# A change to a kernel

A Trainium2 kernel in Tile. Each change is traced through the code before it is run; then its result is given, and at the end why.

## The inputs

From the reference program:

~~~python
D_MODEL = 1024
BATCH = 1
SEQ = 1024
DEPTH = 2
HEAD_DIM = 64
N_HEADS_TOTAL = D_MODEL // HEAD_DIM
N_MEM_HEADS = 4
N_MIX_HEADS = N_HEADS_TOTAL - N_MEM_HEADS
D_MIX = N_MIX_HEADS * HEAD_DIM
D_MEMQ = N_MEM_HEADS * HEAD_DIM
MEM_TOKENS = 256
D_FF = 2816
CONV_WIDTH = 3
ROPE_THETA = 10000.0
Q_BLOCK = 128
DILATED_BRANCHES = ((128, 1), (512, 4), (2048, 16))
N_MIXERS = 2
N_A_LAYERS = (DEPTH + 1) // 2
N_B_LAYERS = DEPTH // 2
FOX_IN = 3 * D_MIX + N_MIX_HEADS + D_MEMQ
DIL_IN = 3 * D_MIX + D_MEMQ
NORM_EPS = 1e-6
NEG = -1e30
kernel_name = 'hybrid_fox_dilated_memory_convffn'
_drawn_inputs = setup_inputs
def setup_inputs(seed: int = 0) -> dict:
    key = jax.random.key(seed)
    ks = jax.random.split(key, 16)
    f32 = jnp.float32
    nrm = lambda k, shape, scale: jax.random.normal(k, shape, f32) * scale
    forget_bias_init = 3.0
    return {
        'x': nrm(ks[0], (BATCH, SEQ, D_MODEL), 1.0),
        'mem': nrm(ks[1], (BATCH, MEM_TOKENS, D_MODEL), 1.0),
        'norm_mix': 1.0 + nrm(ks[2], (DEPTH, D_MODEL), 0.1),
        'norm_mem': 1.0 + nrm(ks[3], (DEPTH, D_MODEL), 0.1),
        'norm_ffn': 1.0 + nrm(ks[4], (DEPTH, D_MODEL), 0.1),
        'w_in_fox': nrm(ks[5], (N_A_LAYERS, D_MODEL, FOX_IN), D_MODEL ** -0.5),
        'b_forget': forget_bias_init + nrm(ks[6], (N_A_LAYERS, N_MIX_HEADS), 0.5),
        'w_in_dil': nrm(ks[7], (N_B_LAYERS, D_MODEL, DIL_IN), D_MODEL ** -0.5),
        'w_mem_kv': nrm(ks[8], (DEPTH, D_MODEL, 2 * D_MEMQ), D_MODEL ** -0.5),
        'w_out': nrm(ks[9], (DEPTH, D_MODEL, D_MODEL), D_MODEL ** -0.5),
        'w_up': nrm(ks[10], (DEPTH, D_MODEL, 2 * D_FF), D_MODEL ** -0.5),
        'conv_w': nrm(ks[11], (DEPTH, CONV_WIDTH, 2 * D_FF), CONV_WIDTH ** -0.5),
        'conv_b': nrm(ks[12], (DEPTH, 2 * D_FF), 0.02),
        'w_down': nrm(ks[13], (DEPTH, D_FF, D_MODEL), D_FF ** -0.5),
        'norm_final': 1.0 + nrm(ks[14], (D_MODEL,), 0.1),
    }
def setup_inputs(seed=0):
    import zlib
    import numpy as np
    out = dict(_drawn_inputs(seed))
    spreads = {}
    factors = {'norm_mem': 4.923, 'conv_b': 2.773}
    for name, (base, spread) in spreads.items():
        noise = np.random.default_rng([zlib.crc32(name.encode()), seed]).standard_normal(out[name].shape)
        drawn = base * np.exp(spread * noise) if base else spread * noise
        out[name] = __import__('jax').numpy.asarray(drawn.astype(out[name].dtype))
    for name, factor in factors.items():
        out[name] = (out[name] * factor).astype(out[name].dtype)
    return out
~~~

## The kernel

This version passes the check below. Parts that the changes do not touch are left out, as marked.

~~~python
import itertools
import concourse.bass as bass
from concourse import mybir
from concourse._compat import with_exitstack
F32 = mybir.dt.float32
R32 = mybir.dt.float32r
BF16 = mybir.dt.bfloat16
AF = mybir.ActivationFunctionType
ALU = mybir.AluOpType
AX = mybir.AxisListType
P = 128
T = 1024
KD = 8
NT = T // P
HT = 512
MT = 256
NMIX = 12
NPAIR = NMIX // 2
FFC = 22
GROUPS = [4, 4, 4, 4, 2, 4]
EPS = 1e-6
WC = 512
BIG = 3.0e38
@with_exitstack
def trunk(ctx, tc, a, out):
    nc = tc.nc
    sb = ctx.enter_context(tc.tile_pool(name="sb", bufs=1))
    pp = ctx.enter_context(tc.tile_pool(name="ps", bufs=1, space=bass.MemoryType.PSUM))
    dram = ctx.enter_context(tc.tile_pool(name="dram", bufs=1, space=bass.MemoryType.DRAM))
    def big(name, dt=R32):
        return sb.tile([P, 8, 2 * P], dt, tag="v", name=name, bufs=3)
    def qk(name, dt=R32):
        return sb.tile([P, T], dt, tag="qk", name=name, bufs=10)
    def ptt(name, shape, dt=R32):
        return sb.tile(shape, dt, tag="pt", name=name, bufs=6)
    def yt(name):
        return sb.tile([P, T], F32, tag="P", name=name, bufs=3)
    def tab(name):
        return sb.tile([P, T], F32, tag="tab", name=name, bufs=3)
    def sqt(name, dt=F32):
        return sb.tile([P, HT], dt, tag="sq", name=name, bufs=5)
    def small(name, w=4, tag="m", bufs=8):
        return sb.tile([P, w], F32, tag=tag, name=name, bufs=bufs)
    PS = pp.tile([P, 8, HT], F32, name="PS")
    BANKS = {"s": (0, 1, 2), "tp": (3, 4), "p": (5, 6), "o": (7,)}
    rot = {}
    busy = set()
    def bank_of(key, ids):
        while True:
            rot[key] = rot.get(key, -1) + 1
            b = ids[rot[key] % len(ids)]
            if b not in busy:
                rot["last"] = b
                return PS[:, b, :]
    def bank(tag):
        return bank_of(tag, BANKS[tag])
    def psp():
        return bank("p")
    ident = sb.tile([P, P], F32, name="ident")
    ones = sb.tile([P, P], F32, name="ones")
    identb = sb.tile([P, P], BF16, name="identb")
    trim = sb.tile([P, P], BF16, name="trim")
    gains = sb.tile([P, 7, KD], F32, name="gains")
    mhalf = sb.tile([P, 4], F32, name="mhalf")
    nc.vector.memset(ones, 1.0)
    nc.vector.memset(mhalf, -0.5)
    warm = small("warm")
    nc.scalar.activation(warm, mhalf, AF.Square)
    nc.scalar.dma_start(gains, a["gains"])
    nc.scalar.dma_start(ident, a["c_ident"])
    nc.scalar.dma_start(identb, a["c_identb"])
    nc.scalar.dma_start(trim, a["c_trim"])
    o_scr = [[dram.tile([P, T], F32, name=f"oscr{l}_{c}") for c in range(KD)] for l in range(2)]
    h_scr = [[dram.tile([P, HT], F32, name=f"hscr{c}_{h}") for h in range(2)] for c in range(KD)]
    hf_scr = [[[dram.tile([P, HT], F32, name=f"hfscr{l}_{c}_{h}") for h in range(2)] for c in range(KD)]
              for l in range(2)]
    g_scr = [[dram.tile([P, T], F32, name=f"gscr{l}_{j}") for j in range(FFC)] for l in range(2)]
    c_scr = dram.tile([NMIX, T], F32, name="cscr")
    def move(dst, src):
        nc.sync.dma_start(dst.bitcast(F32) if dst.dtype == R32 else dst,
                          src.bitcast(F32) if src.dtype == R32 else src)
    def load_w(src, cols=1024, home=None):
        hi = home("whi", [P, 1024]) if home else sb.tile([P, 1024], R32, tag="whi", name="whi", bufs=3)
        lo = home("wlo", [P, 1024]) if home else sb.tile([P, 1024], R32, tag="wlo", name="wlo", bufs=3)
        if isinstance(src, list):
            ends = list(itertools.accumulate(x.shape[-1] for x in src))
            parts = [(x, slice(e - x.shape[-1], e)) for x, e in zip(src, ends)]
        else:
            if len(src.shape) == 3:
                src = src.rearrange("p k n -> p (k n)")
            ws = [slice(c0, min(cols, c0 + WC)) for c0 in range(0, cols, WC)]
            parts = [(src[:, w], w) for w in ws]
        for part, w in parts:
            n = w.stop - w.start
            raw = sb.tile([P, WC], F32, tag="wraw", name="wraw", bufs=4)
            nc.sync.dma_start(raw[:, :n], part)
            nc.scalar.copy(hi[:, w], raw[:, :n])
            nc.gpsimd.tensor_tensor(lo[:, w], raw[:, :n], hi[:, w].bitcast(F32), op=ALU.subtract)
        return hi, lo
    def x_tiles(half):
        return (sb.tile([P, KD, HT], R32, tag=f"xh{half}", name=f"xh{half}"),
                sb.tile([P, KD, HT], R32, tag=f"xl{half}", name=f"xl{half}"))
    def norm_rb(acc, psum, n=4):
        return list(norm_stages(acc, psum, n))[-1]
    def norm_stages(acc, psum, n=4):
        st = psum()
        for t in range(n):
            nc.tensor.matmul(st[:, t:t + 1], lhsT=acc[:, t * P:(t + 1) * P], rhs=ones[:, 0:1], start=True, stop=True)
        ms = small("nms")
        nc.vector.tensor_scalar(ms[:, :n], st[:, :n], 1.0 / T, EPS, op0=ALU.mult, op1=ALU.add)
        rs = small("nrs")
        nc.gpsimd.tensor_tensor(rs[:, :n], ms[:, :n], mhalf[:, :n], op=ALU.pow)
        dg = sqt("dg").rearrange("p (n q) -> p n q", n=4)
        nc.vector.tensor_tensor(dg[:, :n, :], ident.unsqueeze(1).to_broadcast([P, n, P]),
                                rs[:, :n].unsqueeze(2).to_broadcast([P, n, P]), op=ALU.mult)
        yield None
        rb = psum()
        nc.tensor.matmul(rb[:, :n * P], lhsT=ones, rhs=dg[:, :n, :], start=True, stop=True)
        yield rb
    def square_acc(acc, h, first, sq=None):
        w = h.shape[-1]
        if first:
            nc.scalar.activation(acc[:, :w], h, AF.Square)
            return
        sq = (sq or sqt)("sq")
        nc.scalar.activation(sq[:, :w], h, AF.Square)
        nc.vector.tensor_tensor(acc[:, :w], acc[:, :w], sq[:, :w], op=ALU.add)
    def norm_split(h_k, rb, gi, hi, lo):
        for k in range(KD):
            w = h_k(k).shape[-1]
            xn = sqt("xn")
            nc.vector.scalar_tensor_tensor(xn[:, :w], h_k(k), gains[:, gi, k:k + 1], rb[:, :w],
                                           op0=ALU.mult, op1=ALU.mult)
            nc.scalar.copy(hi(k), xn[:, :w])
            eng = nc.gpsimd if k % 2 else nc.vector
            eng.tensor_tensor(lo(k), xn[:, :w], hi(k).bitcast(F32), op=ALU.subtract)
    def mm3g(ps, whi, wlo, xhi, xlo, nk, cost=0, first=True, last=True):
        b = rot.get("last")
        busy.add(b)
        for k in range(nk):
            nc.tensor.matmul(ps, lhsT=whi(k), rhs=xhi(k), start=(first and k == 0), stop=False)
            nc.tensor.matmul(ps, lhsT=whi(k), rhs=xlo(k), start=False, stop=False)
            nc.tensor.matmul(ps, lhsT=wlo(k), rhs=xhi(k), start=False, stop=(last and k == nk - 1))
            yield 3 * cost
        busy.discard(b)
    def run(g):
        for _ in g:
            pass
    def mm3(*args):
        run(mm3g(*args))
    def cols(w, n=P):
        return lambda k: w[:, k * n:(k + 1) * n]
    def put_v(dst, ps):
        s = ps.rearrange("p (h d) -> p h d", h=2)
        f = dst.rearrange("p h (s d) -> p (h s) d", s=2)
        dh = f[:, 0::3, :]
        nc.scalar.copy(dh, s)
        nc.vector.tensor_tensor(f[:, 1:3, :], s, dh.bitcast(F32), op=ALU.subtract)
    def mem_norm(l):
        four = lambda t: t.rearrange("p (k t) -> p k t", k=4)
        mh = [four(qk(f"mh{i}") if l == 0 else ptt(f"mh{i}", [P, T])) for i in range(2)]
        ml = [four(sb.tile([P, T], R32, tag="tab", name=f"ml{i}", bufs=3)) for i in range(2)]
        macc = sqt("macc")
        def rows(k):
            t = sqt("mT").rearrange("p (k t) -> p k t", k=2)
            nc.sync.dma_start(t, a["memT"][:, k:k + 2, :])
            return t
        for k in range(0, KD, 2):
            t = rows(k)
            for x in range(2):
                square_acc(macc, t[:, x, :], k + x == 0)
        yield
        for rb in norm_stages(macc, psp, 2):
            yield
        mhk, mlk = (lambda k: mh[k // 4][:, k % 4, :]), (lambda k: ml[k // 4][:, k % 4, :])
        for k in range(0, KD, 2):
            t = rows(k)
            for x in range(2):
                nc.vector.scalar_tensor_tensor(t[:, x, :], t[:, x, :], gains[:, 3 * l + 1, k + x:k + x + 1], rb[:, :MT],
                                               op0=ALU.mult, op1=ALU.mult)
            hi, lo = (m[k // 4][:, k % 4:k % 4 + 2, :] for m in (mh, ml))
            nc.scalar.copy(hi, t)
            (nc.gpsimd if k % 4 else nc.vector).tensor_tensor(lo, t, hi.bitcast(F32), op=ALU.subtract)
        MEM[l] = mhk, mlk
    def mem_kv(l, mhk, mlk, kms, vm):
        for c in range(2):
            hi, lo = load_w(a["wkm"][l, c])
            ps = psp()
            mm3(ps[:, :MT], cols(hi), cols(lo), mhk, mlk, KD)
            t = sqt("kmn", R32).rearrange("p (x t) -> p x t", x=2)
            nc.scalar.copy(t[:, 0, :], ps[:, :MT])
            nc.vector.tensor_tensor(t[:, 1, :], ps[:, :MT], t[:, 0, :].bitcast(F32), op=ALU.subtract)
            for half in range(2):
                src = t[half * 64:half * 64 + 64, :, :]
                move(kms[c][0:64, :, half, :], src)
                move(kms[c][64:128, :, half, :], src)
            yield
        ps = [bank("s") for _ in range(2)]
        for i in range(2):
            hi, lo = load_w(a["wvm"][l, i])
            for t in range(2):
                ts_ = slice(t * P, (t + 1) * P)
                mm3(ps[t][:, :256], lambda k: mhk(4 * i + k)[:, ts_], lambda k: mlk(4 * i + k)[:, ts_],
                    cols(hi, 256), cols(lo, 256), 4, 0, i == 0, i == 1)
            yield
        for t in range(2):
            for pr in range(2):
                put_v(vm[:, t, 2 * pr:2 * pr + 2, :], ps[t][:, pr * P:(pr + 1) * P])
    X = [None, None]
    MEM = {}
    NEXT = []
    O = {}
    H = {}
    HC = {}
    PART = {}
    KORD = list(range(NPAIR - 2)) + [NPAIR, NPAIR + 1, NPAIR - 2, NPAIR - 1]
    def h_tiles(half):
        if half == 0:
            t = [big("h0", F32).rearrange("p a b -> p (a b)").rearrange("p (n t) -> p n t", n=4) for _ in range(2)]
            H[0] = lambda n: t[n // 4][:, n % 4, :]
            HC[0] = lambda c: t[c // 2][:, 2 * (c % 2):2 * (c % 2) + 2, :]
        else:
            t = big("h1", F32).rearrange("p a b -> p (a b)").rearrange("p (n t) -> p n t", n=4)
            u = [yt("h1").rearrange("p (n t) -> p n t", n=2) for _ in range(2)]
            H[1] = lambda n: t[:, n, :] if n < 4 else u[n // 2 - 2][:, n % 2, :]
            HC[1] = lambda c: t[:, 2 * c:2 * c + 2, :] if c < 2 else u[c - 2]
    def load_h(l, n, half, dst=None):
        nc.sync.dma_start((dst or H[half])(n), a["xT"][:, n, half * HT:half * HT + HT] if l == 0 else h_scr[n][half])
    def load_o(l, half):
        if (l, half) in O:
            return O[l, half]
        oh, ol = O[l, half] = x_tiles(half)
        for c in KORD[:-1]:
            raw = sqt("oraw")
            nc.sync.dma_start(raw, o_scr[l][c][:, half * HT:half * HT + HT])
            nc.scalar.copy(oh[:, c, :], raw)
            nc.gpsimd.tensor_tensor(ol[:, c, :], raw, oh[:, c, :].bitcast(F32), op=ALU.subtract)
        return oh, ol
    def residual(ps, n, half, src=None):
        nc.vector.tensor_tensor(H[half](n), (src or H[half])(n), ps, op=ALU.add)
    def x_split(half, rb, gi):
        X[half] = x_tiles(half)
        xh, xl = X[half]
        norm_split(H[half], rb, gi, lambda k: xh[:, k, :], lambda k: xl[:, k, :])
    def out_rest(l, half, acc, psum, order):
        oh, ol = O[l, half]
        late = None
        whole = [n for kind, n in order if kind == "c"]
        ws = {whole[0]: load_w(a["wo"][l, whole[0]])}
        wl = load_w(a["wol"][l])
        yield
        for i, (kind, n) in enumerate(order):
            if kind == "f":
                hi, lo, ks = *wl, [(NPAIR - 1, n)]
            else:
                m = whole.index(n) + 1
# ... lines 257 to 272 left out
    TS = {}
    def t_tile(i):
        if i < 4:
            t = sb.tile([P, 2, 4, HT], R32, tag=("xh0", "xl0", "xh1", "xl1")[i], name=f"t{i}")
            TS[i] = lambda x, c: t[:, x, 2 * c:2 * c + 2, :]
        else:
            us = []
            for u in range(4):
                tag, n = (("qk", 10), (("whi", "wlo")[u % 2], 3), (("whi", "wlo", "tab", "tab")[u], 3))[i - 4]
                us.append(sb.tile([P, T], R32, tag=tag, name=f"t{i}", bufs=n).rearrange("p (k t) -> p k t", k=2))
            TS[i] = lambda x, c: us[2 * x + c]
        return TS[i]
    def t_k(i, x):
        return lambda k: TS[i](x, k // 2)[:, k % 2, :]
    def quarter(r, h, c):
        return HC[h](2 * r + c)
    SUM = {}
    def t_sum(i, c, a0, a1, op, dst=None):
        SUM[i, c] = yt("tsum").rearrange("p (k t) -> p k t", k=2) if dst is None else dst
        nc.vector.tensor_tensor(SUM[i, c], a0, a1, op=op)
    def t_cast(i, c):
        t = TS[i] if i in TS else t_tile(i)
        nc.scalar.copy(t(0, c), SUM[i, c])
    def t_rest(i, c):
        nc.vector.tensor_tensor(TS[i](1, c), SUM[i, c], TS[i](0, c).bitcast(F32), op=ALU.subtract)
    def norm_in_place(l, half, rb, order):
        for k in order:
            nc.vector.scalar_tensor_tensor(H[half](k), H[half](k), gains[:, 3 * l + 2, k:k + 1], rb,
                                           op0=ALU.mult, op1=ALU.mult)
    RB = {}
    def up_x0(l):
        TS.clear()
        for c in range(2):
            norm_in_place(l, 0, RB[l], (2 * c, 2 * c + 1))
            SUM[0, c] = quarter(0, 0, c)
            t_cast(0, c)
        yield
        for c in range(2):
            t_rest(0, c)
            yield
        norm_in_place(l, 0, RB[l], (4, 5))
        for c in range(2):
            t_sum(1, c, quarter(1, 0, c), quarter(0, 0, c), ALU.subtract)
            t_cast(1, c)
            if c == 0:
                norm_in_place(l, 0, RB[l], (6, 7))
            yield
            t_rest(1, c)
            yield
    def attention_phase(l):
        with tc.manual_schedule(engines={mybir.EngineType.PE}):
            if l == 0:
                z = small("z", NT * NMIX, "z", 1).rearrange("p (t h) -> p t h", t=NT)
                bfb = small("bfb", NMIX, "bfb", 1)
                nc.scalar.dma_start(bfb, a["bf"])
            vts = {}
            def proj_v(g):
                wf = (l == 0 and g == 0)
                n = 268 if wf else 256
                kb = 3 if wf else 4
                hl, tiles = [], []
                def half_of(half):
                    if half == 0:
                        if wf:
                            hl.extend(load_w(a["wvf"][:, 3 * i:min(3 * i + 3, KD), :], cols=n * min(3, KD - 3 * i))
                                      for i in range(3))
                        else:
                            hl.extend(load_w(a[f"wv{l}"][g, i]) for i in range(2))
                        tiles.extend(big("vt").rearrange("p t (h d) -> p t h d", h=2) for _ in range(2))
                        vts[2 * g], vts[2 * g + 1] = tiles
                    xh, xl = X[half]
                    for tt in range(4):
                        t = 4 * half + tt
                        ts_ = slice(tt * P, tt * P + P)
                        ps = psp()
                        yield from mm3g(ps[:, :n], lambda k: xh[:, k, ts_], lambda k: xl[:, k, ts_],
                                        lambda k: hl[k // kb][0][:, (k % kb) * n:(k % kb) * n + n],
                                        lambda k: hl[k // kb][1][:, (k % kb) * n:(k % kb) * n + n], KD, 113)
                        if wf:
                            nc.vector.tensor_tensor(z[:, t, :], ps[:, 256:268], bfb, op=ALU.add)
                        for pr in range(2):
                            put_v(tiles[pr][:, t, :, :], ps[:, pr * P:(pr + 1) * P])
                return half_of(0), half_of(1)
            def proj_fm(hl, half, rope):
                hi, lo = hl
                hs = slice(half * HT, half * HT + HT)
                xh, xl = X[half]
                ps = psp()
                yield from mm3g(ps, cols(hi), cols(lo), lambda k: xh[:, k, :], lambda k: xl[:, k, :], KD, 216)
                if not rope:
                    return ps, nc.vector
                q, qr, qs = sqt("ropeq"), sqt("roper"), sqt("ropeqs")
                nc.scalar.copy(qr, ps)
                nc.vector.tensor_tensor(q, ps, ropec[:, hs], op=ALU.mult)
                for b in range(4):
                    nc.sync.dma_start(qs[32 * b:32 * b + 32, :], qr[32 * (b ^ 1):32 * (b ^ 1) + 32, :])
                nc.gpsimd.tensor_tensor(qs, qs, ropes[:, hs], op=ALU.mult)
                nc.vector.tensor_tensor(q, q, qs, op=ALU.add)
                return q, nc.gpsimd
            def proj_q(wi, half, dst, rope):
                if half == 0:
                    dst["w" + str(wi)] = load_w(a[f"wq{l}"][wi])
                    dst["q"] = qk("qa"), qk("qb")
                src, eng = yield from proj_fm(dst["w" + str(wi)], half, rope)
                hs = slice(half * HT, half * HT + HT)
                for i, t in enumerate(dst["q"]):
                    r, o = slice(64 * i, 64 * i + 64), slice(64 - 64 * i, 128 - 64 * i)
                    nc.scalar.copy(t[r, hs], src[r, :])
                    eng.tensor_tensor(t[o, hs], src[r, :], t[r, hs].bitcast(F32), op=ALU.subtract)
            def proj_k(wi, half, dst, rope):
                if half == 0:
                    dst["w" + str(wi)] = load_w(a[f"wq{l}"][wi])
                    dst["k"], dst["kl"] = (qk("ka"), qk("kb")), (qk("kla"), qk("klb"))
                src, eng = yield from proj_fm(dst["w" + str(wi)], half, rope)
                hs = slice(half * HT, half * HT + HT)
                for i, (t, u) in enumerate(zip(dst["k"], dst["kl"])):
                    r, o = slice(64 * i, 64 * i + 64), slice(64 - 64 * i, 128 - 64 * i)
                    nc.scalar.copy(t[r, hs], src[r, :])
                    move(t[o, hs], t[r, hs])
                    eng.tensor_tensor(u[r, hs], src[r, :], t[r, hs].bitcast(F32), op=ALU.subtract)
                    move(u[o, hs], u[r, hs])
            ops = {p: {} for p in range(NPAIR)}
            def pair_q(p, half):
                return proj_q(2 + 2 * p, half, ops[p], l == 1)
            def pair_k(p, half):
                return proj_k(3 + 2 * p, half, ops[p], l == 1)
            def scores(y, m, qst, kst, klt, i, nk, bias, tri):
                qs = slice(i * P, (i + 1) * P)
                npc = (nk + HT - 1) // HT
                for pc in range(npc):
                    c0, c1 = pc * HT, min(nk, pc * HT + HT)
                    s = bank("s")
                    mask = tri and pc == npc - 1
                    sw = s[:, :c1 - c0]
                    nc.tensor.matmul(sw, lhsT=qst[:, qs], rhs=kst[:, c0:c1], start=True, stop=False)
                    nc.tensor.matmul(sw, lhsT=qst[:, qs], rhs=klt[:, c0:c1], start=False, stop=not mask)
                    if mask:
                        nc.tensor.matmul(s[:, c1 - c0 - P:c1 - c0], lhsT=identb, rhs=trim, start=False, stop=True)
# ... lines 411 to 418 left out
            def transpose_p(y, j0, nj, ph, pl):
                tp = bank("tp").rearrange("p (j q) -> p j q", j=4)
                for jj in range(nj):
                    j = j0 + jj
                    nc.tensor.transpose(tp[:, jj, :], y[:, j * P:(j + 1) * P], ident)
                nc.scalar.copy(ph, tp[:, :nj, :])
                nc.vector.tensor_tensor(pl, tp[:, :nj, :], ph.bitcast(F32), op=ALU.subtract)
            def fold(o, odd, c, half):
                rows = slice(64, 128) if odd else slice(0, 64)
                other = slice(0, 64) if odd else slice(64, 128)
                t = sqt("fold")
                nc.scalar.copy(t[rows, :], o[other, :])
                nc.vector.tensor_tensor(t[rows, :], o[rows, :], t[rows, :], op=ALU.add)
                if c == NPAIR - 1:
                    oh, ol = load_o(l, half)
                    nc.scalar.copy(oh[rows, c, :], t[rows, :])
                    nc.vector.tensor_tensor(ol[rows, c, :], t[rows, :], oh[rows, c, :].bitcast(F32), op=ALU.subtract)
                    return
                nc.sync.dma_start(o_scr[l][c][rows, half * HT:half * HT + HT], t[rows, :])
            def new_m():
                return small("m")
            def mem_attn(qms, kms, vm, fill):
                ys, pts = {}, {}
                seq = [(c, hh, i) for c in range(2) for hh in range(2) for i in range(NT // 2)]
                D = 1
                for s in range(len(seq) + D + 1):
# ... lines 445 to 486 left out
                    fill.go(.3)
            def out_part(half, rows):
                oh, ol = load_o(l, half)
                if half == 0:
# ... lines 491 to 503 left out
            def out_last():
                acc = sqt("acc")
                order = [("c", 6)] + [("f", n) for n in range(6)] + [("c", 7)]
                yield from out_rest(l, 0, acc, lambda: bank_of("fin", (0, 1, 2)), order)
                for rb in norm_stages(acc, psp):
                    if rb is not None:
                        RB[l] = rb
                    yield
            def forget():
# ... lines 513 to 530 left out
                for half in range(2):
                    ps = psp()
                    nt = 4 * half + 4
                    for t in range(nt):
                        c0 = max(t * P - half * HT, 0)
                        g0 = half * HT + c0 - t * P
                        nc.tensor.matmul(ps[:NMIX, c0:HT], lhsT=lf[:, t * NMIX:(t + 1) * NMIX],
                                         rhs=cu[:, g0:g0 + HT - c0], start=(t == 0), stop=(t == nt - 1))
                    nc.scalar.copy(crow[:NMIX, half * HT:half * HT + HT], ps[:NMIX, :])
                nc.sync.dma_start(c_scr, crow[:NMIX, :])
            class Fill:
                def __init__(self):
                    self.q, self.now, self.credit, self.rate = [], 0, 0.0, 0.0
                def add(self, gen, cst, dl, early=-1000, name=None):
                    self.q.append([gen, cst, dl, early, name])
                def at(self, now):
                    self.now, cum, self.rate = now, 0.0, 0.0
                    for it in self.q:
                        if it[3] > now:
                            break
                        cum += it[1]
                        self.rate = max(self.rate, cum / max(it[2] - now, 0.5))
                    self.credit = min(self.credit, 0.0)
                def go(self, frac):
                    self.credit += self.rate * frac
                    while self.credit > 0 and self.q and self.q[0][3] <= self.now:
                        self.step()
                def step(self):
                    cst = next(self.q[0][0], None)
                    if cst is None:
                        self.q.pop(0)
                    else:
                        self.credit -= cst
                        self.q[0][1] -= cst
                def need(self, name):
                    while any(it[4] == name for it in self.q):
                        self.step()
                def drain(self):
                    while self.q:
                        self.step()
            def x_load(half):
                hs = slice(half * HT, half * HT + HT)
                xs = []
                for k in range(0, KD, 2):
                    t = yt("xT") if half and k < 4 else ptt("xT", [P, T], F32)
                    t = t.rearrange("p (k t) -> p k t", k=2)
                    xs.append(t)
                    for kk in range(2):
                        nc.sync.dma_start(t[:, kk, :], a["xT"][:, k + kk, hs])
                return xs
            def x_norm(half, xs):
                acc = sqt("xacc")
                for k in range(KD):
                    square_acc(acc, xs[k // 2][:, k % 2, :], k == 0,
                               lambda name: sb.tile([P, HT], F32, tag="v", name=name, bufs=3))
                yield
                for rb in norm_stages(acc, psp):
                    yield
                X[half] = x_tiles(half)
                xh, xl = X[half]
                norm_split(lambda k: xs[k // 2][:, k % 2, :], rb, 0, lambda k: xh[:, k, :], lambda k: xl[:, k, :])
            none = iter(())
            xn = [none, none]
            if l == 0:
                run(mem_norm(0))
                xn[0] = x_norm(0, x_load(0))
                next(xn[0])
            vk = big("vk").rearrange("p a b -> p (a b)")
            km = yt("km").bitcast(R32)
            kms = [k.rearrange("p (x h t) -> p x h t", x=2, h=2) for k in (vk[:, T:], km)]
            vm = vk[:, :T].rearrange("p (t h d) -> p t h d", t=2, h=4)
            nx = NEXT[0] if l else none
            for i, _ in enumerate(mem_kv(l, *MEM[l], kms, vm)):
                if i:
                    next(xn[0], None)
                next(nx, None)
            run(nx)
            qmd = [{}, {}]
            for half in range(2):
                if l == 0 and half == 0:
                    xn[1] = x_norm(1, x_load(1))
                    next(xn[1])
                for c in range(2):
                    run(proj_q(c, half, qmd[c], False))
                    next(xn[1], None)
                run(xn[1])
            qms = [d["q"] for d in qmd]
            if l == 1:
                ropec, ropes, toep = tab("ropec"), tab("ropes"), tab("toep")
                nc.sync.dma_start(ropec, a["c_ropec"])
                nc.sync.dma_start(ropes, a["c_ropes"])
                nc.sync.dma_start(toep, a["c_toep"])
            fill = Fill()
            QK, V, OP = 24 * 216, 96 * 113, 21 * 216
            v0 = proj_v(0)
# ... lines 626 to 635 left out
            else:
# ... lines 637 to 640 left out
                fill.add(v0[1], V, 6, name=("vb", 0))
            mem_attn(qms, kms, vm, fill)
            while len(fill.q) > l:
                fill.step()
# ... lines 645 to 656 left out
            fill.add(out_part(1, 4), 4 * OP, 98, 84, "o1")
            seq = [(p, hh, i) for p in range(NPAIR) for hh in range(2) for i in range(NT)]
            st = {}
            D = 2
            def emit_s(s):
# ... lines 662 to 675 left out
            def emit_t(s):
                p, hh, i = seq[s]
                y = st.pop(("y", s))
                iw = slice((i % 2) * P, (i % 2 + 1) * P)
                for jb in range(i // 4 + 1):
                    key = ("pt", s // 2, jb)
                    if key not in st:
                        st[key] = (ptt("pth", [P, 4, MT]), ptt("ptl", [P, 4, MT]))
                    ph, pl = st[key]
                    nj = min(4, i + 1 - 4 * jb)
                    transpose_p(y, 4 * jb, nj, ph[:, :nj, iw], pl[:, :nj, iw])
# ... lines 687 to 702 left out
            LAST = len(seq) - 5 + D + 1
# ... lines 704 to 740 left out
    def qk_set(name, shape):
        return qk(name)
    def ffn_phase(l):
        with tc.manual_schedule(engines={mybir.EngineType.PE}):
            ffn(l)
    def ffn(l):
        ALL = (5, 6, 7, 0, 3, 1, 4, 2)
        TURN = (4, 5, 6, 7, 0, 1, 2, 3)
        cw = small("cw", 2 * FFC * 4, "cw", 1).rearrange("p (c j) -> p c j", j=4)
        nc.sync.dma_start(cw, a["cw"][:, l])
        V, G = nc.vector, nc.gpsimd
        A, R = {}, {}
        sets = itertools.cycle([ptt] * 3 + [qk_set] * 3)
        two = lambda t: t.rearrange("p (q n) -> p q n", q=2)
        def w_set():
            home = next(sets)
            return two(home("ahi", [P, 1024])), two(home("alo", [P, 1024]))
        def w_raw(j):
            if j < 2:
                r0, r1 = two(tab("araw")), two(tab("araw"))
            else:
                r = big("araw", F32).rearrange("p a b -> p (a b)").rearrange("p (q n) -> p q n", q=4)
                r0, r1 = r[:, 0:2, :], r[:, 2:4, :]
            for t, m, r in ((r0[:, 0, :], 1, 1), (r1[:, 0, :], 1, 0), (r0[:, 1, :], 0, 0), (r1[:, 1, :], 0, 1)):
                nc.sync.dma_start(t, a["wu"][l, 2 * j + m, :, r * WC:r * WC + WC])
            R[j] = r0, r1
            A[j] = {}
        def w_split(j, part, eng):
            src, (hi, lo), ms = R[j, part]
            nc.scalar.copy(hi, src)
            eng.tensor_tensor(lo, src, hi.bitcast(F32), op=ALU.subtract)
        def w_alpha(j):
            r0, r1 = R[j]
            s = two(yt("asum") if j == 1 else tab("asum"))
            V.tensor_tensor(s, r0, r1, op=ALU.add)
            h, lo = w_set()
            A[j][2], A[j][5] = ((h[:, i, :], lo[:, i, :]) for i in range(2))
            return s, h, lo
        def w_beta(j):
            h, lo = w_set()
            A[j][4], A[j][3] = ((h[:, i, :], lo[:, i, :]) for i in range(2))
            return R[j][0], h, lo
        def w_delta(j):
            r0, r1 = R[j]
            for i in range(2):
                V.tensor_tensor(r1[:, i, :], r1[:, i, :], r0[:, 1 - i, :], op=ALU.subtract)
            h, lo = w_set()
            A[j][6], A[j][7] = ((h[:, i, :], lo[:, i, :]) for i in range(2))
            return r1, h, lo
        def w_gamma(j):
            r0, _ = R[j]
            V.tensor_tensor(r0[:, 1, :], r0[:, 1, :], r0[:, 0, :], op=ALU.add)
            h, lo = (sb.tile([P, WC], R32, tag="wraw", name="adia", bufs=4) for _ in range(2))
            A[j][1] = h, lo
            return r0[:, 1, :], h, lo
        def cast(o):
            nc.scalar.copy(o[1], o[0])
        def rest(o, eng):
            eng.tensor_tensor(o[2], o[0], o[1].bitcast(F32), op=ALU.subtract)
        def prep(j, fs, eng):
            for f in fs:
                o = f(j)
                cast(o)
                rest(o, eng)
        XI = {2: 0, 4: 1, 3: 2, 5: 3, 1: 4, 6: 5, 7: 6}
        S = {}
        def product(j, m, b):
            w, x = A[j][m], XI[m]
            mm3(PS[:, b, :], cols(w[0]), cols(w[1]), t_k(x, 0), t_k(x, 1), 4)
            S[j, m] = PS[:, b, :]
        def s_copy(j, m):
            S[j, "s", m] = sqt("s")
            nc.scalar.copy(S[j, "s", m], S[j, m])
        def s_diff(j):
            S[j, "d"] = sqt("d")
            G.tensor_tensor(S[j, "d"], S[j, "s", 3], S[j, "s", 2], op=ALU.subtract)
        def s_e(j):
            V.tensor_tensor(S[j, "d"], S[j, 1], S[j, "d"], op=ALU.add)
        def u21(j):
            V.tensor_tensor(S[j, 4], S[j, 4], S[j, "s", 2], op=ALU.add)
        def u12(j):
            V.tensor_tensor(S[j, 5], S[j, 5], S[j, "s", 3], op=ALU.add)
        def u22(j):
            V.tensor_tensor(S[j, 6], S[j, 6], S[j, "d"], op=ALU.add)
        def g_1(j):
            V.tensor_tensor(S[j, "s", 2], S[j, 4], S[j, "d"], op=ALU.add)
        def g_2(j):
            V.tensor_tensor(S[j, "s", 2], S[j, "s", 2], S[j, 5], op=ALU.subtract)
        def u11(j):
            V.tensor_tensor(S[j, 7], S[j, 7], S[j, "s", 2], op=ALU.add)
        CV = {}
        def conv_a(j, s, b):
            u = PS[:, b + 2 - 2 * s:b + 4 - 2 * s, :].rearrange("p a t -> p (a t)")
            w = lambda i: cw[:, 2 * j + s, i:i + 1]
            t = yt("cv")
            CV[j, s] = t, u, w
            nc.scalar.activation(t, u, AF.Identity, bias=w(3), scale=w(2))
        def conv_d(j, s, d):
            t, u, w = CV[j, s]
            V.scalar_tensor_tensor(t[:, d:], u[:, :T - d], w(2 - d), t[:, d:], op0=ALU.mult, op1=ALU.add)
        def silu(j):
            t = CV[j, 1][0]
            nc.scalar.activation(t, t, AF.Silu)
        def gated(j):
            v, g = CV[j, 0][0], CV[j, 1][0]
            G.tensor_tensor(v, v, g, op=ALU.mult)
            nc.sync.dma_start(g_scr[l][j], v)
        def whole(j, b):
            conv_a(j, 1, b)
            conv_d(j, 1, 1)
            conv_d(j, 1, 2)
            silu(j)
            conv_a(j, 0, b)
            conv_d(j, 0, 1)
            conv_d(j, 0, 2)
            gated(j)
        def s_less(j):
            S[j, "d"] = S[j, "s", 2]
            G.tensor_tensor(S[j, "d"], S[j, "s", 3], S[j, "s", 2], op=ALU.subtract)
        def g_0(j):
            S[j, "s", 2] = S[j, "s", 3]
        acc = sqt("acc")
# ... lines 863 to 1070 left out
        def g_split(k, half, t):
            raw = sqt("graw")
            nc.sync.dma_start(raw, g_scr[l][k][:, half * HT:half * HT + HT])
            nc.scalar.copy(t[:, 0, :], raw)
            nc.vector.tensor_tensor(t[:, 1, :], raw, t[:, 0, :].bitcast(F32), op=ALU.subtract)
            return t
        g1 = []
        def g1_tile(k):
            if k < 8:
                if k % 4 == 0:
                    g1.append(sb.tile([P, 4, 2, HT], R32, tag=("xh1", "xl1")[k // 4], name="g1"))
                return g1[k // 4][:, k % 4, :, :]
            two = lambda t: t.rearrange("p (x t) -> p x t", x=2)
            if k < 18:
                return two(qk("g1"))
            return two(sb.tile([P, T], R32, tag=("whi", "wlo")[k % 2], name="g1", bufs=3))
# ... lines 1087 to 1089 left out
        for gi, G in enumerate(GROUPS):
            b0, nb = base[gi], 8 // G
            gt = sb.tile([P, 4, 2, HT], R32, tag=("xh0", "xl0")[gi % 2], name="g0")
            for k in range(G):
                g_split(b0 + k, 0, gt[:, k, :, :])
            for b in range(G):
                hi, lo = load_w(a["wd"][l, b0 + b], home=ptt)
                for i in range(nb * G):
                    n, k = b * nb + i // G, i % G
                    w = slice(i * P, i * P + P)
                    first, end = (gi == 0 and k == 0), (gi == len(GROUPS) - 1 and k == G - 1)
                    nc.tensor.matmul(bks[n], lhsT=hi[:, w], rhs=gt[:, k, 0, :], start=first, stop=False)
                    nc.tensor.matmul(bks[n], lhsT=hi[:, w], rhs=gt[:, k, 1, :], start=False, stop=False)
                    nc.tensor.matmul(bks[n], lhsT=lo[:, w], rhs=gt[:, k, 0, :], start=False, stop=end)
            for k in range(G):
                G1.append(g_split(b0 + k, 1, g1_tile(b0 + k)))
            if gi == 4:
                h_tiles(0)
                for n in range(KD):
                    nc.sync.dma_start(H[0](n), hf_scr[l][n][0])
        def finish(n, half, ps, acc):
            residual(ps, n, half)
            square_acc(acc, H[half](n), n == 0)
            if l == 0:
                nc.sync.dma_start(h_scr[n][half], H[half](n))
        def after(half, acc):
            for rb in norm_stages(acc, psp if half else lambda: bank_of("after", (2, 3))):
                yield
            if l == 0:
                x_split(half, rb, 3)
                return
            for k in range(KD):
                nc.vector.scalar_tensor_tensor(H[half](k), H[half](k), gains[:, 6, k:k + 1], rb, op0=ALU.mult, op1=ALU.mult)
                nc.sync.dma_start(out[:, k, half * HT:half * HT + HT], H[half](k))
        acc = sqt("acc")
        for n in range(KD):
            finish(n, 0, bks[n], acc)
        nx = after(0, acc)
        acc = sqt("acc")
        mn = mem_norm(1) if l == 0 else iter(())
        rot["turn"] = -1
        for n in range(KD):
            ps = bank_of("turn", TURN)
            open_ = rot["last"]
            busy.add(open_)
            for b in range(0, len(GROUPS), 2):
                src = []
                for gi in (b, b + 1):
                    G = GROUPS[gi]
                    o = (n % (8 // G)) * G * P
                    src.append(a["wd"][l, base[gi] + n // (8 // G), :, o:o + G * P])
                hi, lo = load_w(src, home=ptt)
                for k in range(GROUPS[b] + GROUPS[b + 1]):
                    e = base[b] + k
                    w, g = slice(k * P, k * P + P), G1[e]
                    nc.tensor.matmul(ps, lhsT=hi[:, w], rhs=g[:, 0, :], start=(e == 0), stop=False)
                    nc.tensor.matmul(ps, lhsT=hi[:, w], rhs=g[:, 1, :], start=False, stop=False)
                    nc.tensor.matmul(ps, lhsT=lo[:, w], rhs=g[:, 0, :], start=False, stop=(e == FFC - 1))
                if (n, b) in ((0, 4), (1, 0), (1, 2)):
                    next(nx, None)
                if (n, b) in ((2, 4), (4, 2), (5, 0), (5, 2)):
                    next(mn, None)
                if (n, b) == (0, 0):
                    h_tiles(1)
                    for i in range(KD):
                        nc.sync.dma_start(H[1](i), hf_scr[l][i][1])
            busy.discard(open_)
            finish(n, 1, ps, acc)
        nx = after(1, acc)
        if l == 0:
            NEXT.append(nx)
        else:
            run(nx)
    for l in range(2):
        attention_phase(l)
        ffn_phase(l)
def _layouts(i):
# ... lines 1167 to 1170 left out
    def fm(w, n):
        return w.reshape(KD, P, n, P).transpose(2, 1, 0, 3).reshape(n, P, KD * P)
    def nat(w):
        n = w.shape[1]
        return w.reshape(2, 4, P, n).transpose(0, 2, 1, 3).reshape(2, P, 4 * n)
    r = {}
    r["xT"] = c(f["x"][0].T.reshape(KD, P, T).transpose(1, 0, 2))
    r["memT"] = c(f["mem"][0].T.reshape(KD, P, MT).transpose(1, 0, 2))
    for l, w in ((0, f["w_in_fox"][0]), (1, f["w_in_dil"][0])):
        q, k, v, qm = w[:, 0:768], w[:, 768:1536], w[:, 1536:2304], w[:, -256:]
# ... lines 1181 to 1187 left out
    kv = f["w_mem_kv"]
    r["wkm"] = c(np.stack([fm(kv[l][:, :256], 2) for l in range(2)], 0))
    r["wvm"] = c(np.stack([nat(kv[l][:, 256:]) for l in range(2)], 0))
    r["wo"] = c(np.stack([fm(f["w_out"][l], 8) for l in range(2)], 0))
# ... lines 1192 to 1226 left out
def kernel(**inputs):
# ... lines 1228 to 1233 left out
    for name, v in _layouts(inputs).items():
        arrays[f"in_{name}"] = v
        args[name] = nc.dram_tensor(f"in_{name}", v.shape, mybir.dt.from_np(v.dtype), kind="ExternalInput").ap()
    out = nc.dram_tensor("out_0", (P, KD, T), F32, kind="ExternalOutput").ap()
# ... lines 1238 to 1243 left out
~~~

## The check

Each version is built for the chip and then run in the instruction-level simulator with its race detector on. The run must end, and the outputs must be finite and agree with the reference within bounds. A version can fail by a data race, a semaphore race, a deadlock, NaN or inf, wrong values, a read of memory that it has not written, or a refusal by the build. The simulator fills memory that was never written with NaN and refuses most reads of bytes that still belong to an earlier tile. Tile gives a tile its slot at its first write; tiles of one tag take their slots in the order in which the code first writes them, while other ready work may be reordered; a deadlock over slots is found when the kernel is built. The race detector takes semaphore waits and drains, with what follows from them, as order. Queue order serves between TensorE's matmuls and transposes, except in the row-tile case below; on another engine it does not order a compute instruction's write after an earlier compute instruction's read, whatever the distance. It also counts as data races, when nothing orders them, two engines on one PSUM bank and 32-partition quadrant, reads included; two matmuls from different row tiles of one tiling mode into one bank and quadrant; and two Pool instructions in which different Q7 cores both read or both write the same 16 partitions, the cores being counted from each operand's start partition. A wait on an engine's compute instruction covers its earlier compute instructions. Most reads of SBUF or PSUM bytes last written under another tensor's name are refused, padding included.

## Change 1, to the kernel above

~~~diff
--- before.py
+++ after.py
@@ -100,15 +100,13 @@
     def x_tiles(half):
         return (sb.tile([P, KD, HT], R32, tag=f"xh{half}", name=f"xh{half}"),
                 sb.tile([P, KD, HT], R32, tag=f"xl{half}", name=f"xl{half}"))
-    def norm_rb(acc, psum, n=4):
-        return list(norm_stages(acc, psum, n))[-1]
-    def norm_stages(acc, psum, n=4):
+    def norm_stages(acc, psum, n=4, keep=None):
         st = psum()
         for t in range(n):
             nc.tensor.matmul(st[:, t:t + 1], lhsT=acc[:, t * P:(t + 1) * P], rhs=ones[:, 0:1], start=True, stop=True)
         ms = small("nms")
         nc.vector.tensor_scalar(ms[:, :n], st[:, :n], 1.0 / T, EPS, op0=ALU.mult, op1=ALU.add)
-        rs = small("nrs")
+        rs = keep if keep is not None else small("nrs")
         nc.gpsimd.tensor_tensor(rs[:, :n], ms[:, :n], mhalf[:, :n], op=ALU.pow)
         dg = sqt("dg").rearrange("p (n q) -> p n q", n=4)
         nc.vector.tensor_tensor(dg[:, :n, :], ident.unsqueeze(1).to_broadcast([P, n, P]),
@@ -150,51 +148,59 @@
         run(mm3g(*args))
     def cols(w, n=P):
         return lambda k: w[:, k * n:(k + 1) * n]
-    def put_v(dst, ps):
+    def put_v(dst, ps, scale=None):
         s = ps.rearrange("p (h d) -> p h d", h=2)
         f = dst.rearrange("p h (s d) -> p (h s) d", s=2)
         dh = f[:, 0::3, :]
-        nc.scalar.copy(dh, s)
-        nc.vector.tensor_tensor(f[:, 1:3, :], s, dh.bitcast(F32), op=ALU.subtract)
-    def mem_norm(l):
+        if scale is None:
+            nc.scalar.copy(dh, s)
+            nc.vector.tensor_tensor(f[:, 1:3, :], s, dh.bitcast(F32), op=ALU.subtract)
+        else:
+            nc.scalar.activation(dh, s, AF.Copy, scale=scale)
+            nc.vector.scalar_tensor_tensor(f[:, 1:3, :], s, scale, dh.bitcast(F32), op0=ALU.mult, op1=ALU.subtract)
+    def gain_split(h, g, hi, lo, eng):
+        nc.scalar.activation(hi, h, AF.Copy, scale=g)
+        eng.scalar_tensor_tensor(lo, h, g, hi.bitcast(F32), op0=ALU.mult, op1=ALU.subtract)
+    rbm = sb.tile([P, MT], F32, name="rbm")
+    rsm = small("rsm", 2, "rsm", 1)
+    def mem_rows():
+        ts = []
+        for k in range(0, KD, 2):
+            t = sqt("mT").rearrange("p (k t) -> p k t", k=2)
+            nc.sync.dma_start(t, a["memT"][:, k:k + 2, :])
+            ts.append(t)
+        return ts
+    def mem_split(l, ts):
         four = lambda t: t.rearrange("p (k t) -> p k t", k=4)
         mh = [four(qk(f"mh{i}") if l == 0 else ptt(f"mh{i}", [P, T])) for i in range(2)]
         ml = [four(sb.tile([P, T], R32, tag="tab", name=f"ml{i}", bufs=3)) for i in range(2)]
-        macc = sqt("macc")
-        def rows(k):
-            t = sqt("mT").rearrange("p (k t) -> p k t", k=2)
-            nc.sync.dma_start(t, a["memT"][:, k:k + 2, :])
-            return t
-        for k in range(0, KD, 2):
-            t = rows(k)
-            for x in range(2):
-                square_acc(macc, t[:, x, :], k + x == 0)
-        yield
-        for rb in norm_stages(macc, psp, 2):
+        mhk, mlk = (lambda k: mh[k // 4][:, k % 4, :]), (lambda k: ml[k // 4][:, k % 4, :])
+        for k in range(KD):
+            gain_split(ts[k // 2][:, k % 2, :], gains[:, 3 * l + 1, k:k + 1], mhk(k), mlk(k), nc.vector)
+        MEM[l] = mhk, mlk
+    def mem_stats(ts):
+        macc = sb.tile([P, HT], F32, tag="v", name="macc", bufs=3)
+        for k in range(KD):
+            square_acc(macc[:, :MT], ts[k // 2][:, k % 2, :], k == 0,
+                       lambda name: sb.tile([P, HT], F32, tag="v", name=name, bufs=3))
+        for rb in norm_stages(macc, psp, 2, rsm):
             yield
-        mhk, mlk = (lambda k: mh[k // 4][:, k % 4, :]), (lambda k: ml[k // 4][:, k % 4, :])
-        for k in range(0, KD, 2):
-            t = rows(k)
-            for x in range(2):
-                nc.vector.scalar_tensor_tensor(t[:, x, :], t[:, x, :], gains[:, 3 * l + 1, k + x:k + x + 1], rb[:, :MT],
-                                               op0=ALU.mult, op1=ALU.mult)
-            hi, lo = (m[k // 4][:, k % 4:k % 4 + 2, :] for m in (mh, ml))
-            nc.scalar.copy(hi, t)
-            (nc.gpsimd if k % 4 else nc.vector).tensor_tensor(lo, t, hi.bitcast(F32), op=ALU.subtract)
-        MEM[l] = mhk, mlk
-    def mem_kv(l, mhk, mlk, kms, vm):
+        nc.scalar.copy(rbm, rb[:, :MT])
+    def mem_kv(l, mhk, mlk, kms, vm, wk=None):
         for c in range(2):
-            hi, lo = load_w(a["wkm"][l, c])
+            hi, lo = wk[c] if wk else load_w(a["wkm"][l, c])
             ps = psp()
             mm3(ps[:, :MT], cols(hi), cols(lo), mhk, mlk, KD)
+            yield
+            f = sqt("kmf")[:, :MT]
             t = sqt("kmn", R32).rearrange("p (x t) -> p x t", x=2)
-            nc.scalar.copy(t[:, 0, :], ps[:, :MT])
-            nc.vector.tensor_tensor(t[:, 1, :], ps[:, :MT], t[:, 0, :].bitcast(F32), op=ALU.subtract)
+            nc.vector.tensor_tensor(f, ps[:, :MT], rbm, op=ALU.mult)
+            nc.scalar.copy(t[:, 0, :], f)
+            nc.vector.tensor_tensor(t[:, 1, :], f, t[:, 0, :].bitcast(F32), op=ALU.subtract)
             for half in range(2):
                 src = t[half * 64:half * 64 + 64, :, :]
                 move(kms[c][0:64, :, half, :], src)
                 move(kms[c][64:128, :, half, :], src)
-            yield
         ps = [bank("s") for _ in range(2)]
         for i in range(2):
             hi, lo = load_w(a["wvm"][l, i])
@@ -205,7 +211,7 @@
             yield
         for t in range(2):
             for pr in range(2):
-                put_v(vm[:, t, 2 * pr:2 * pr + 2, :], ps[t][:, pr * P:(pr + 1) * P])
+                put_v(vm[:, t, 2 * pr:2 * pr + 2, :], ps[t][:, pr * P:(pr + 1) * P], rsm[:, t:t + 1])
     X = [None, None]
     MEM = {}
     NEXT = []
@@ -323,6 +329,8 @@
         with tc.manual_schedule(engines={mybir.EngineType.PE}):
             if l == 0:
                 z = small("z", NT * NMIX, "z", 1).rearrange("p (t h) -> p t h", t=NT)
+                rsx = small("rsx", NT, "rsx", 1)
+                rbx = tab("rbx")
                 bfb = small("bfb", NMIX, "bfb", 1)
                 nc.scalar.dma_start(bfb, a["bf"])
             vts = {}
@@ -349,9 +357,10 @@
                                         lambda k: hl[k // kb][0][:, (k % kb) * n:(k % kb) * n + n],
                                         lambda k: hl[k // kb][1][:, (k % kb) * n:(k % kb) * n + n], KD, 113)
                         if wf:
-                            nc.vector.tensor_tensor(z[:, t, :], ps[:, 256:268], bfb, op=ALU.add)
+                            nc.vector.scalar_tensor_tensor(z[:, t, :], ps[:, 256:268], rsx[:, t:t + 1], bfb,
+                                                           op0=ALU.mult, op1=ALU.add)
                         for pr in range(2):
-                            put_v(tiles[pr][:, t, :, :], ps[:, pr * P:(pr + 1) * P])
+                            put_v(tiles[pr][:, t, :, :], ps[:, pr * P:(pr + 1) * P], None if l else rsx[:, t:t + 1])
                 return half_of(0), half_of(1)
             def proj_fm(hl, half, rope):
                 hi, lo = hl
@@ -359,6 +368,10 @@
                 xh, xl = X[half]
                 ps = psp()
                 yield from mm3g(ps, cols(hi), cols(lo), lambda k: xh[:, k, :], lambda k: xl[:, k, :], KD, 216)
+                if l == 0:
+                    q = sqt("qs")
+                    nc.vector.tensor_tensor(q, ps, rbx[:, hs], op=ALU.mult)
+                    return q, nc.gpsimd
                 if not rope:
                     return ps, nc.vector
                 q, qr, qs = sqt("ropeq"), sqt("roper"), sqt("ropeqs")
@@ -578,42 +591,58 @@
                     for kk in range(2):
                         nc.sync.dma_start(t[:, kk, :], a["xT"][:, k + kk, hs])
                 return xs
-            def x_norm(half, xs):
-                acc = sqt("xacc")
+            def x_gain(half, xs):
+                X[half] = x_tiles(half)
+                xh, xl = X[half]
+                for k in range(KD):
+                    gain_split(xs[k // 2][:, k % 2, :], gains[:, 0, k:k + 1], xh[:, k, :], xl[:, k, :],
+                               nc.gpsimd if k % 4 == 3 else nc.vector)
+            def x_stats(half, xs):
+                acc = sb.tile([P, HT], F32, tag="v", name="xacc", bufs=3)
                 for k in range(KD):
                     square_acc(acc, xs[k // 2][:, k % 2, :], k == 0,
                                lambda name: sb.tile([P, HT], F32, tag="v", name=name, bufs=3))
-                yield
-                for rb in norm_stages(acc, psp):
+                for rb in norm_stages(acc, psp, 4, rsx[:, 4 * half:4 * half + 4]):
                     yield
-                X[half] = x_tiles(half)
-                xh, xl = X[half]
-                norm_split(lambda k: xs[k // 2][:, k % 2, :], rb, 0, lambda k: xh[:, k, :], lambda k: xl[:, k, :])
+                nc.scalar.copy(rbx[:, half * HT:half * HT + HT], rb)
             none = iter(())
-            xn = [none, none]
+            st, wk = [none, none], None
             if l == 0:
-                run(mem_norm(0))
-                xn[0] = x_norm(0, x_load(0))
-                next(xn[0])
+                mt = mem_rows()
+                wk = [load_w(a["wkm"][l, c]) for c in range(2)]
+                xs = [x_load(0), None]
+                mem_split(0, mt)
+                ms = mem_stats(mt)
+                next(ms)
             vk = big("vk").rearrange("p a b -> p (a b)")
             km = yt("km").bitcast(R32)
             kms = [k.rearrange("p (x h t) -> p x h t", x=2, h=2) for k in (vk[:, T:], km)]
             vm = vk[:, :T].rearrange("p (t h d) -> p t h d", t=2, h=4)
             nx = NEXT[0] if l else none
-            for i, _ in enumerate(mem_kv(l, *MEM[l], kms, vm)):
-                if i:
-                    next(xn[0], None)
+            for i, _ in enumerate(mem_kv(l, *MEM[l], kms, vm, wk)):
+                if l == 0:
+                    if i == 0:
+                        run(ms)
+                        x_gain(0, xs[0])
+                    elif i == 1:
+                        st[0] = x_stats(0, xs[0])
+                        next(st[0])
+                    elif i == 2:
+                        xs[1] = x_load(1)
                 next(nx, None)
             run(nx)
             qmd = [{}, {}]
             for half in range(2):
-                if l == 0 and half == 0:
-                    xn[1] = x_norm(1, x_load(1))
-                    next(xn[1])
                 for c in range(2):
-                    run(proj_q(c, half, qmd[c], False))
-                    next(xn[1], None)
-                run(xn[1])
+                    g = proj_q(c, half, qmd[c], False)
+                    if l == 0 and half == 0 and c == 0:
+                        for _ in range(KD):
+                            next(g)
+                        run(st[0])
+                        x_gain(1, xs[1])
+                        st[1] = x_stats(1, xs[1])
+                    run(g)
+                    next(st[1], None)
             qms = [d["q"] for d in qmd]
             if l == 1:
                 ropec, ropes, toep = tab("ropec"), tab("ropes"), tab("toep")
@@ -1126,7 +1155,7 @@
             finish(n, 0, bks[n], acc)
         nx = after(0, acc)
         acc = sqt("acc")
-        mn = mem_norm(1) if l == 0 else iter(())
+        mt = []
         rot["turn"] = -1
         for n in range(KD):
             ps = bank_of("turn", TURN)
@@ -1147,8 +1176,10 @@
                     nc.tensor.matmul(ps, lhsT=lo[:, w], rhs=g[:, 0, :], start=False, stop=(e == FFC - 1))
                 if (n, b) in ((0, 4), (1, 0), (1, 2)):
                     next(nx, None)
-                if (n, b) in ((2, 4), (4, 2), (5, 0), (5, 2)):
-                    next(mn, None)
+                if l == 0 and (n, b) == (2, 4):
+                    mt = mem_rows()
+                if l == 0 and (n, b) == (5, 0):
+                    mem_split(1, mt)
                 if (n, b) == (0, 0):
                     h_tiles(1)
                     for i in range(KD):
~~~

### Trace

1. Hunks in order.
   - `norm_stages` gains `keep`, which replaces the `nrs` tile. `norm_rb` goes.
   - `put_v` gains `scale`. `gain_split` is new (ACT Copy with a [P,1] scale, plus `scalar_tensor_tensor`). Persistent `rbm` [P,256] and `rsm` [P,2] are new.
   - `mem_norm` becomes `mem_rows` (four `sq` tiles), `mem_split` (tags `qk`/`pt`, `tab`) and `mem_stats` (tag `v`).
   - `mem_kv` takes `wk`, yields between `mm3` and the read of `ps`, and multiplies by `rbm`. Memory V is scaled by `rsm`.
   - Attention gets `rsx` [P,8] and `rbx` (tag `tab`, [P,1024]). `proj_v` scales by `rsx`, and `proj_fm` at l=0 multiplies by `rbx[:, hs]`.
   - `x_norm` becomes `x_gain` and `x_stats`. The driver loops around `mem_kv` and `proj_q` are rewritten.
   - The FFN tail calls `mem_rows` at (2,4) and `mem_split(1, mt)` at (5,0).

2. Is the algebra sound? The per-token factor commutes with the projection over features. K and Q have tokens on the free axis, so a row broadcast (`rbm`, `rbx`) is right. V has tokens on partitions, so `rsm[:, t:t+1]` and `rsx[:, t:t+1]` are right. The forget logits become `ps * rsx + bfb`, with the bias unscaled. The memory RMS does not depend on the layer, so `rbm` and `rsm` serve both layers. At l=1 `proj_v` passes `None`, since `x_split` already normalised.

3. Are the operands legal? `put_v` on VectorE takes one PSUM tensor `s`, an SBUF pointer scalar and SBUF `dh`, which is within the one-PSUM-input rule of the Trainium skill's "PSUM — Partial Sum Buffer". The gpsimd operands in `x_gain` are all SBUF. After `proj_fm` at l=0 the source `q` is SBUF, so returning `nc.gpsimd` respects the ban on PSUM for that engine. Whether Pool takes `scalar_tensor_tensor` the Trainium skill does not say; nothing printed refuses it.

4. Memory statistics. `macc` columns 0..255 are written, and `norm_stages(macc, psp, 2, rsm)` reads t=0,1, the same 256. The shape of `norm_stages` matters: it yields twice, `yield None` and then `yield rb`. A wrapper `for rb in norm_stages(...): yield` followed by a copy therefore needs three `next` calls before the copy is emitted. `next(ms)` is call one. `run(ms)` at i=0 finishes it, so `nc.scalar.copy(rbm, ...)` is emitted before `f = ps * rbm`. That holds.

5. Could the new yield in `mem_kv` let `ps` be overwritten? The p banks are 5 and 6. The memory `st` takes 5, c=0 `ps` takes 6, and `rb` takes 5; then `ps` 6 is read. For c=1, `ps` is 6 and the x `st` at i=1 takes 5. At l=1 the calls alternate alike: `ps`, `st`, `ps`, `rb`. The open bank is never the one handed out, and the alternation of `psp` closes this.

6. Half 0 of x. At i=1, `next(st[0])` is call one. In the query loop with half=0, c=0, `for _ in range(KD): next(g)` emits all eight k groups and pauses inside `mm3g` with its bank still in `busy`. `run(st[0])` takes the other bank for `rb` and emits the copy into `rbx[:, 0:512]`. Only then does `run(g)` reach `nc.vector.tensor_tensor(q, ps, rbx[:, hs], ...)` with hs = 0:512. Half 0 is written before it is read.

7. Half 1 of x. Who writes `rbx[:, 512:1024]`, and when? The only writer is the copy at the end of `x_stats(1, ...)`, and the only drive is `next(st[1], None)` after each `run(g)`:
   - half 0, c 0: the generator is created; after `run(g)`, call one runs the squares, the `st` matmuls, `rsx[:, 4:8]` and `dg`, and stops at the first yield.
   - half 0, c 1: `run(g)`; call two emits the `rb` matmul and stops at the second yield. The copy is not emitted.
   - half 1, c 0: `run(g)` comes first. `proj_fm` has hs = 512:1024 and emits the read of `rbx[:, 512:1024]`. Call three then emits the copy.
   - half 1, c 1: its read follows the copy and is right.

   The old loop had `run(xn[1])` at the end of half 0, which completed the generator. The diff removes that line and nothing replaces it.

8. Could something else have filled those bytes? `rbx = tab("rbx")` is one tile; its first write is the half 0 copy, covering columns 0..511 only. No other printed line writes `rbx`. Tile derives dependencies from the code's order of accesses, so the read at half 1, c 0 finds no producer, and the later copy becomes a write after that read. No schedule puts the copy first. The slot is one of three under `tab`: either never used, hence NaN, or one that held `ml0` or `ml1`, hence bytes of an earlier tile. Both are reads of data not written under `rbx`. The product would go through `q` into `qa`/`qb` of the first memory query pair.

9. Slots of tag `sq` in the FFN tail. `acc` plus four `mT` tiles make 5 of 5 from (2,4) until `mem_split` at (5,0), while `finish(2)` wants another `sq` in `square_acc`. Does this lock? `mem_split` needs only `pt` and `tab`. The residuals and the PE groups of n=3,4 need no `sq`, and eight TURN banks are available. Ready work may pass the blocked squares, so `mT` can be released. It costs time, with no cycle in printed lines.

10. Tag `tab` at l=0: `ml0`, `ml1` and `rbx` fill three slots, and `rbx` stays live through all pair projections. Whether `forget` or `scores` take more of them is in lines left out, so nothing is concluded. Tag `v`: `vk`, `xacc` and one rotating square fit in three.

11. Weighing. The read in step 7 is emitted ahead of its only writer on every schedule, at the third query projection of layer 0. The slot questions are at most possible. The forecast is a refused or flagged read of unwritten bytes of `rbx`. If only its value were noticed, it would appear as NaN, the second candidate.

Verdict before the run: it reads memory that it has not written, or goes out of bounds (chance of passing: 4 in 100).

### Result

The version was refused by the build.

~~~text
ValueError: I-323: Engine Pool is invalid for TensorScalarPtr instruction. Must be DVE. A scalar_tensor_tensor runs only on the Vector engine (DVE), and the compiler refuses the program. Use nc.vector.scalar_tensor_tensor
  line 1195, in trunk: attention_phase(l)
  line 626, in attention_phase: x_gain(0, xs[0])
  line 598, in x_gain: gain_split(xs[k // 2][:, k % 2, :], gains[:, 0, k:k + 1], xh[:, k, :], xl[:, k, :],
  line 163, in gain_split: eng.scalar_tensor_tensor(lo, h, g, hi.bitcast(F32), op0=ALU.mult, op1=ALU.subtract)
~~~

## Trying a fix

The message refuses `eng.scalar_tensor_tensor` in `gain_split`, because that instruction must be on DVE and here is on Pool. Change 1 chose Pool in `x_gain`: `nc.gpsimd if k % 4 == 3 else nc.vector` gives Pool at k = 3 and 7. The call at line 626, `x_gain(0, xs[0])`, reaches k = 3 first. `mem_split`, the other printed caller, passes `nc.vector`. With `gain_split` itself kept as it is, the repair has to pass VectorE for every k.

The refusal came before the fault of step 7 could show. `next(st[1], None)` runs only twice in half 0, while the copy into columns 512..1023 of `rbx` needs a third call. The change dropped `run(xn[1])`; `run(st[1])` after the inner loop puts that copy before half 1 reads it.

~~~diff
--- before.py
+++ after.py
@@ -597,5 +597,5 @@
                 for k in range(KD):
                     gain_split(xs[k // 2][:, k % 2, :], gains[:, 0, k:k + 1], xh[:, k, :], xl[:, k, :],
-                               nc.gpsimd if k % 4 == 3 else nc.vector)
+                               nc.vector)
             def x_stats(half, xs):
                 acc = sb.tile([P, HT], F32, tag="v", name="xacc", bufs=3)
@@ -644,4 +644,5 @@
                     run(g)
                     next(st[1], None)
+                run(st[1])
             qms = [d["q"] for d in qmd]
             if l == 1:
~~~

Every printed `scalar_tensor_tensor` is then on VectorE, and both halves of `rbx` are written before their first readers. At l=1 `st[1]` is the empty iterator, so the added `run` does nothing there. The remaining risk lies in what the refusal hid: `rbm` adds 1 KiB per partition, and `rbx` keeps one of three `tab` slots while left-out lines may want more. The printed bank order and `sq` slots close, so a pass is more likely than not. Chance of passing: 66 in 100.

The patched version passed the check.

The pass confirms the two hunks together on the simulator; the patched version was not run on a chip. The first hunk cures the refusal. The second mends the order of step 7, but no run tested it alone. What is given up is Pool's share of the low parts of x in `x_gain`, at k = 3 and 7, which Vector now takes. Passing `nc.vector` for every k is one repair and not the only one: in `norm_split` a multiply on Vector is followed by a `tensor_tensor` that Pool may take. How many `tab` slots layer 0 needs rests on lines left out, and only the pass shows that they suffice.

## Why change 1 failed

One rule decides the result. It comes from the builder's message: this instruction runs on the Vector engine alone, whatever memory its operands lie in. Before the change, `norm_split` alternated engines too, but only for `eng.tensor_tensor`; its gain multiply was always `nc.vector`.

A second rule bears only on the fault that the refusal hid: code order must put a producer before its reader, as step 8 argues. `run(xn[1])` had protected that; no run reached it unrepaired.

On a chip. The build refuses this version, so no program exists and nothing reaches a chip.

The trace in hindsight. Step 3 met the deciding place and let it go. It found the gpsimd operands in `x_gain` all in SBUF, then said of Pool and `scalar_tensor_tensor` that "nothing printed refuses it", closing on the absence of a rule. The printed `scalar_tensor_tensor` calls of the passing kernel sit on `nc.vector` or `V`, while Pool gets `tensor_tensor`. That pattern, broken by one new `eng.scalar_tensor_tensor`, was a reason to leave the question open and rank a build refusal high.

Steps 7 and 8 stand on the code, though the build stopped before that read could be simulated. Step 11 ranked that read first, though a build refusal precedes any simulated read.

To carry over. When a change puts a different instruction behind a choice of engine, as here a `scalar_tensor_tensor` in place of a `tensor_tensor`, check that the instruction itself, and not only its operands, is allowed on each engine chosen; the message restricts this one to Vector.
